# A change to a kernel

A Trainium2 kernel in raw Bass. Each change is traced through the code before it is run; then its result is given, and at the end why.

## The inputs

From the reference program:

~~~python
D_MODEL = 1024
BATCH = 1
SEQ = 256
DEPTH = 2
CHUNK = 64
HG_HEADS = 4
HG_DK = 128
HG_W = HG_HEADS * HG_DK
RET_HEADS = 4
RET_DK = 128
RET_DV = 256
RET_QK = RET_HEADS * RET_DK
RET_V = RET_HEADS * RET_DV
ML_HEADS = 4
ML_DK = 128
ML_DV = 256
ML_QK = ML_HEADS * ML_DK
ML_V = ML_HEADS * ML_DV
CONV_W = 4
D_FF = 4 * D_MODEL
EPS = 1e-6
GATE_CAP = 15.0
ROPE_BASE = 10000.0
N_EVEN = (DEPTH + 1) // 2
N_ODD = DEPTH // 2
EVEN_IN = 4 * HG_W + 2 * RET_QK + 2 * RET_V
EVEN_OUT = HG_W + RET_V
ODD_IN = 2 * ML_QK + 2 * ML_V + 2 * ML_HEADS
DEPTH_2 = 1
N_HEADS = 8
HEAD_DIM = 128
ATTN_WIDTH = N_HEADS * HEAD_DIM
CONV_WIDTH = 1024
CONV_K = 3
MOBA_BLOCK = 256
MOBA_TOPK = 3
Q_CHUNK = 8
N_BUCKETS = 32
MAX_DISTANCE = 128
IN_WIDTHS = (ATTN_WIDTH, ATTN_WIDTH, ATTN_WIDTH, ATTN_WIDTH,
             CONV_WIDTH, CONV_WIDTH, CONV_WIDTH, CONV_WIDTH,
             D_MODEL, D_MODEL)
IN_COLS = sum(IN_WIDTHS)
IN_OFFSETS = tuple(int(o) for o in np.cumsum(IN_WIDTHS)[:-1])
def setup_inputs(seed=0):
    out = dict(first_inputs(seed))
    for name, value in second_inputs(seed + 1).items():
        if name != "x":
            out[name + "_2"] = value
    return out
def setup_inputs(seed=0):
    import zlib
    import numpy as np
    out = dict(_drawn_inputs(seed))
    spreads = {}
    factors = {'hg_lower_bound': 2.934,
     'od_conv_b': 7.458,
     'norm_g_2': 8.0,
     'rel_bias_2': 64.0,
     'w_o_attn_2': 3.774}
    for name, (base, spread) in spreads.items():
        noise = np.random.default_rng([zlib.crc32(name.encode()), seed]).standard_normal(out[name].shape)
        drawn = base * np.exp(spread * noise) if base else spread * noise
        out[name] = __import__('jax').numpy.asarray(drawn.astype(out[name].dtype))
    for name, factor in factors.items():
        out[name] = (out[name] * factor).astype(out[name].dtype)
    return out
~~~

## The kernel

This version passes the check below. Parts that the changes do not touch are left out, as marked.

~~~python
from contextlib import ExitStack
import numpy as np
import concourse.bass as bass
from concourse import mybir
F32 = mybir.dt.float32
F32R = mybir.dt.float32r
U8 = mybir.dt.uint8
ALU = mybir.AluOpType
ACT = mybir.ActivationFunctionType
AX_X = mybir.AxisListType.X
P = 128
D = 1024
SEQ = 256
KT = D // P
TT = SEQ // P
CHUNK = 64
HEADS = 4
# ... lines 18 to 20 left out
ATT_HEADS = 8
# ... lines 22 to 25 left out
UCOLS = 256
# ... lines 27 to 38 left out
LEVELS = (64, 32, 16, 8, 4, 2, 1)
R_NORM = 0
R_LOWER = 64
R_HG, R_RET = 76, 77
# ... lines 43 to 50 stand in the diff
    half = P // 2
    inv = (f32(10000.0) ** (-np.arange(half, dtype=f32) / f32(half))).astype(f32)
# ... lines 53 to 72 left out
    masks = np.zeros((P, len(LEVELS) + 1, P), f32)
    i = np.arange(P)
    for n_level, m in enumerate(LEVELS):
        same = (i[:, None] // (2 * m)) == (i[None, :] // (2 * m))
        masks[:, n_level] = same & (i[:, None] % (2 * m) < m) & (i[None, :] % (2 * m) >= m)
# ... lines 78 to 83 stand in the diff
    def cols(w, c0, n, role):
        us.extend((A, w, c0 + UCOLS * i, role, i) for i in range(n // UCOLS))
    def rows(w, n, role):
        us.extend((B, w, 2 * P * i, role, i) for i in range(n // (2 * P)))
# ... lines 88 to 92 left out
    cols("ev_w_in", 3072, 1024, "rv")
    cols("ev_w_in", 4096, 1024, "rgate")
# ... lines 95 to 102 stand in the diff
    cols("w_in", 0, 1024, "aq")
    cols("w_in", 1024, 1024, "ak")
# ... lines 105 to 107 left out
        for role, c0 in (("cc", 5120), ("cx", 6144), ("cb", 4096), ("cg", 7168)):
# ... lines 109 to 112 left out
    rows("w_o_attn", 1024, "out5")
    rows("w_out", 1024, "out6")
# ... lines 115 to 122 stand in the diff
            us.extend(("B", f"mlp_w2_{layer}", 512 * (j - 1) + 2 * P * i, f"out{2 * layer + 1}", 2 * (j - 1) + i)
                      for i in range(2))
UNITS = weight_units()
NU = len(UNITS)
A_OF = {}
# ... lines 128 to 137 left out
EVAC = {"hf": "act", "hq": "act", "hi": "act", "rq": "dve", "rk": "dve", "rv": "act", "hgate": "act",
# ... lines 139 to 141 left out
FORM = {r: "F" for r in EVAC} | {"hi": "T", "rv": "T", "mv": "T", "av": "T"}
# ... lines 143 to 146 left out
def at(role, i=0):
    return next(u for u, it in enumerate(UNITS) if it[3] == role and it[4] == i)
def last_of(role):
    return max(u for u, it in enumerate(UNITS) if it[3] == role)
def build(nc, a, out):
    ctx = ExitStack()
    with ctx:
# ... lines 154 to 163 left out
        xT = place("xT", (P, KT, SEQ), F32)
        hh = place("hh", (P, KT, SEQ), F32R)
        hl = place("hl", (P, KT, SEQ), F32R)
# ... lines 167 to 171 left out
        work = place("work", (P, KT, SEQ), F32)
# ... lines 173 to 175 left out
        masks = place("masks", (P, 8, P), U8)
        bias = place("bias", (P, ATT_HEADS, SEQ), F32, masks_at - 7168)
        ident = place("ident", (P, P), F32)
        col1 = place("col1", (P, ROWS1), F32)
        col2 = place("col2", (P, ROWS2), F32)
        wg = place("wg", (P, KT, 8), F32)
        mod = place("mod", (P, 24), F32)
# ... lines 183 to 185 left out
        sd = place("sd", (P, 16), F32)
        rs = place("rs", (P, 16), F32)
# ... lines 188 to 199 left out
        gs = place("gs", (P, KT), F32)
# ... lines 201 to 203 left out
        PS = [ctx.enter_context(nc.psum_tensor(f"bank{i}", [P, 512], F32)) for i in range(8)]
        scratch_dram = nc.dram_tensor("bias_scratch", (ATT_HEADS, 384), F32, kind="Internal").ap()
# ... lines 206 to 217 stand in the diff
        block = ctx.enter_context(nc.Block())
        wf = work[:, :, :].rearrange("p k t -> p (k t)")
        ar = arena[:, :]
        def view(lo, *dims):
            v = ar[:, lo:lo + int(np.prod(dims))]
            if len(dims) == 1:
                return v
            if len(dims) == 2:
                return v.rearrange("p (a b) -> p a b", a=dims[0])
            return v.rearrange("p (a b c) -> p a b c", a=dims[0], b=dims[1])
        x_in = view(8192, TT, D)
        rows1, rows2 = ar[:, 10240:10368], ar[:, 10368:10496]
# ... lines 230 to 245 left out
        m_qk = view(0, 2 * HEADS, SEQ)
# ... lines 247 to 256 left out
        a_v, a_g = view(4096, TT, D), view(6144, KT, SEQ)
        c_y = view(8192, KT, SEQ)
# ... lines 259 to 271 stand in the diff
        def items_of(u):
# ... lines 273 to 276 left out
        def x_pairs(n):
            return X_ORDER if 1 <= n <= 4 else (0, 1, 2, 3)
        def x_tiles(n):
            return [2 * b + g for b in x_pairs(n) for g in range(2)]
        LATE = (1, 2, 3)
        x_row = {1: view(10240, SEQ), 2: tables[:, 384:384 + SEQ], 3: view(10240, SEQ)}
        def x_rms(n):
# ... lines 284 to 289 stand in the diff
            return sum(PHASE_KT[q] // 2 for q in range(p) if mlp_too or q not in (1, 3))
# ... lines 291 to 300 left out
        def flat2(t, i):
            return t[:, 2 * i:2 * i + 2, :].rearrange("p k t -> p (k t)")
# ... lines 303 to 323 left out
        def _(eng):
# ... lines 325 to 334 left out
            for u in range(NU):
                if u == 1:
                    eng.dma_start(g_lf, a["tbl"][:, T_MASKS:T_END]).then_inc(S["d_masks"], 16)
                if u == RING:
                    eng.dma_start(tables[:, :], a["tbl"][:, 0:T_CAUSAL]).then_inc(S["d_tables"], 16)
# ... lines 340 to 348 stand in the diff
                    eng.wait_ge(S["d_u"], 16)
                    src = scratch_dram
                    eng.dma_start(bias[:, :, :], bass.AP(tensor=src.tensor, offset=src.offset,
                                                         ap=[[1, P], [384, ATT_HEADS], [1, SEQ]])).then_inc(S["d_bias"], 16)
# ... lines 353 to 361 stand in the diff
                return eng.matmul(o, l, r, start=start, stop=stop, skip_group_check=True)
            def a_first(u, norm):
# ... lines 364 to 371 stand in the diff
                    both(w_hi, hh, k, first=j == 0)
# ... lines 373 to 379 left out
            def a_forward(u, between):
                role, i = UNITS[u][3:]
                w_hi, w_lo, o = slot(wh, u, "A"), slot(wl, u, "A"), bank(u)
                for g in range(2):
                    if g == 1 and between is not None:
                        between()
                    for k in range(KT):
                        first, last = k == 0, k == KT - 1
                        c = slice(g * P, (g + 1) * P)
                        if FORM[role] == "F":
                            dst = o[:, g * SEQ:(g + 1) * SEQ]
# ... lines 391 to 393 left out
                        else:
                            dst = o[:, g * UCOLS:(g + 1) * UCOLS]
# ... lines 396 to 405 left out
            def b_forward(u):
# ... lines 407 to 411 left out
                for g in range(KT):
                    c = slice(g * P, (g + 1) * P)
                    dst = acc_group(g)
# ... lines 415 to 421 left out
            def column_sums(stat_col, sq):
                for tt in range(TT):
                    m = mm(PS[2][:, stat_col + tt:stat_col + tt + 1], sq[:, tt * P:(tt + 1) * P], ones[:, :], True, True)
                return m
# ... lines 426 to 432 stand in the diff
                spread(PS[3][:, 0:P], rs[:, 0:1])
                spread(PS[3][:, P:2 * P], rs[:, 1:2]).then_inc(S["xbc"], 1)
            def prenorm(n):
                x_stats(n)
                x_spread(n)
            def postnorm(n):
# ... lines 439 to 442 left out
                spread(PS[3][:, 3 * P:4 * P], rs[:, 3:4]).then_inc(S["ybc"], 1)
            eng.wait_ge(S["d_small"], 16 * 5)
            eng.transpose(PS[2][:, 0:ROWS1], rows1[0:ROWS1, :], ident[0:ROWS1, 0:ROWS1])
            eng.transpose(PS[2][:, P:P + ROWS2], rows2[0:ROWS2, :], ident[0:ROWS2, 0:ROWS2])
# ... lines 447 to 461 stand in the diff
                if i >= 2:
# ... lines 463 to 480 left out
            def gated_out():
                eng.wait_ge(S["pred"], len(items))
                for h in range(HEADS):
                    dst = PS[2 + h // 2][:, (h % 2) * SEQ:(h % 2 + 1) * SEQ]
# ... lines 485 to 514 left out
            def gate_products():
                eng.wait_ge(S["d_wg"], 32)
                eng.wait_ge(S["h"], 3 * KT)
                for tt in range(TT):
                    for k in range(KT):
                        m = mm(PS[4][:, 8 * tt:8 * tt + 8], work[:, k, tt * P:(tt + 1) * P], wg[:, k, :],
                               k == 0, k == KT - 1)
                m.then_inc(S["gmm"], 1)
            def gate_cumsum():
                eng.wait_ge(S["gsp"], 1)
                eng.wait_ge(S["d_causal"], 16)
                o = PS[4]
                mm(o[:, 32:36], upper, glf[:, 0, :], True, True)
                mm(o[:, 36:40], ones[:, 0:1].broadcast_to([P, P]), glf[:, 0, :], True, False)
                mm(o[:, 36:40], upper, glf[:, 1, :], False, True).then_inc(S["gbm"], 1)
            def gate_rows():
                eng.wait_ge(S["g"], 1)
                for tt in range(TT):
                    m = eng.transpose(PS[7][0:HEADS, tt * P:(tt + 1) * P], gg[:, tt, :], ident[:, :])
                m.then_inc(S["gT"], 1)
            def gate_max():
# ... lines 536 to 539 left out
                for tt in range(TT):
                    m = eng.transpose(PS[7][:, 256 + 4 * tt:260 + 4 * tt], MT[:, tt * P:(tt + 1) * P],
# ... lines 542 to 548 stand in the diff
                mm(o[:, 0:SEQ], k[:, 0:P], q, True, True)
                mm(o[:, SEQ:SEQ + P], k[:, P:2 * P], q[:, P:2 * P], True, True).then_inc(S["msc"], 1)
# ... lines 551 to 585 left out
            def att_out(h):
                eng.wait_ge(S["pt"], h + 1)
                if h >= 2:
                    eng.wait_ge(S["aout_v"], h - 1)
                pt, o = wf[:, 768 + 384 * (h % 2):768 + 384 * (h % 2 + 1)], PS[6 + h % 2]
                mm(o[:, 0:SEQ], a_v[:, 0, h * P:(h + 1) * P], pt[:, 0:SEQ], True, False)
# ... lines 592 to 599 stand in the diff
                if kind != "C":
# ... lines 601 to 603 left out
                if kind == "A":
                    if A_OF[u] >= 2:
                        wait_evac(eng, A_UNITS[A_OF[u] - 2])
                    if u in PRENORM:
# ... lines 608 to 614 stand in the diff
                else:
# ... lines 616 to 641 left out
                if u == at("rgate", 3):
                    gated_out()
                    eng.wait_ge(S["rrs"], 1)
                    head_spread(lambda h: PS[5 + h // 2][:, (h % 2) * SEQ:(h % 2 + 1) * SEQ], rs[:, 8:16]).then_inc(S["rbc"], 1)
# ... lines 646 to 662 stand in the diff
                    eng.wait_ge(S["mev"], 8)
                    eng.wait_ge(S["fls"], 1)
                    head_sums(PS[7], lambda h, g: m_sq[:, h, g * SEQ:(g + 1) * SEQ], 2).then_inc(S["mst"], 1)
                for h in range(ATT_HEADS):
                    if u == a_unit(h):
                        att_scores(h)
                    if u == a_unit(h) + 3:
# ... lines 670 to 681 stand in the diff
        def _(eng):
# ... lines 683 to 687 left out
            def tt(o, x, y, op):
                return eng.tensor_tensor(o, x, y, op)
            def ts(o, x, c1, c2, op0, op1=ALU.bypass):
                return eng.tensor_scalar(o, x, c1, c2, op0, op1)
            def stt(o, x, c, y, op0, op1):
                return eng.scalar_tensor_tensor(out=o, in0=x, scalar=c, in1=y, op0=op0, op1=op1)
# ... lines 694 to 700 left out
            def mod_rows(u):
# ... lines 702 to 708 left out
                stt(o, w[:, KT - 1, :], cf[:, KT - 1:KT], o, ALU.mult, ALU.add).then_inc(S["lo_ada"], 1)
            def gain(n, g):
# ... lines 711 to 717 stand in the diff
                for j in range(1, 4):
                    eng.wait_ge(done, 4 * n + j + 1)
                    link(tt(first, first, pair_of(sq, order[j]), ALU.add))
                tt(first[:, 0:SEQ], first[:, 0:SEQ], first[:, SEQ:2 * SEQ], ALU.add).then_inc(out, 1)
# ... lines 722 to 724 left out
            def prenorm(n):
                if n in LATE:
                    for j, g in enumerate(x_tiles(n)):
                        if j % 4 == 0:
                            eng.wait_ge(S["x_pool"], 2 * (n - 1) + j // 4 + 1)
# ... lines 730 to 754 stand in the diff
                b = X_ORDER[j]
                eng.wait_ge(S["yg"], 4 * n + j + 1)
                tt(yg[:, 2 * b:2 * b + 2, :], yg[:, 2 * b:2 * b + 2, :],
                   PS[3][:, SEQ:2 * SEQ].unsqueeze(1).broadcast_to([P, 2, SEQ]), ALU.mult).then_inc(S["t"], 1)
# ... lines 759 to 776 left out
            tensor(col1[:, :], PS[2][:, 0:ROWS1]).then_inc(S["cols"], 1)
            tensor(col2[:, :], PS[2][:, P:P + ROWS2]).then_inc(S["cols"], 1)
            tensor(u_row[:, P - 1:P - 1 + SEQ], PS[3][0:ATT_HEADS, 0:SEQ]).then_inc(S["u"], 1)
            eng.wait_ge(S["cols"], 2)
            low = [col1[:, R_LOWER + HEADS * r:R_LOWER + HEADS * (r + 1)] for r in range(3)]
            link(tt(lbs[:, 2, :], low[0], low[1], ALU.max))
# ... lines 783 to 791 stand in the diff
            def rope(u):
                i, which = UNITS[u][4], 0 if UNITS[u][3] == "rq" else 1
                dst = r_qk[:, 2 * i:2 * i + 2, which, :]
                tmp = scr2[:, 2 + i % 2, :].rearrange("p (h t) -> p h t", h=2)
                ps = bank(u)[:, :].rearrange("p (h t) -> p h t", h=2)
                half = P // 2
# ... lines 798 to 803 left out
                tt(tmp[half:P], ps[0:half], both(sinT[0:half]), ALU.mult).then_inc(S["evac_dve"], 1)
                eng.wait_ge(S["evac_dve"], evac_value(u))
# ... lines 806 to 817 stand in the diff
                            m = ts(y, ps[:, g, :], w, col1[:, R_CONVB + c:R_CONVB + c + 1], ALU.mult, ALU.add)
# ... lines 819 to 838 left out
            def level_decays(i):
                half, lv = items[i]
# ... lines 841 to 927 left out
            def before(u):
# ... lines 929 to 938 left out
                if u == at("rgate", 3):
                    eng.wait_ge(S["rsd"], 1)
                    eng.reciprocal(rs[:, 8:16], sd[:, 8:16]).then_inc(S["rrs"], 1)
# ... lines 942 to 948 stand in the diff
                        m = stt(gz[:, t, :], PS[4][:, 8 * t:8 * t + 8], rs[:, t:t + 1], gzb[:, :], ALU.mult, ALU.add)
# ... lines 950 to 970 stand in the diff
                               ALU.subtract).then_inc(S["fls"], 1)
# ... lines 972 to 1000 left out
                for h in range(ATT_HEADS):
                    if u == a_unit(h) + 1:
# ... lines 1003 to 1010 stand in the diff
                s = u + AHEAD
# ... lines 1012 to 1112 left out
                        tensor(y_conv[:, 2 * b:2 * b + 2, :].rearrange("p k t -> p (k t)"), PS[4 + b][:, :]).then_inc(S["acc_free4"], 1)
# ... lines 1114 to 1118 left out
                if u == last_of("out5"):
                    for b in range(4):
                        wait_acc(eng, 5, b)
                        wait_evac(eng, at("ma", b))
                        pair = o_ma[:, 2 * b:2 * b + 2, :].rearrange("p k t -> p (k t)")
                        tt(pair, PS[4 + b][:, :], pair, ALU.mult).then_inc(S["acc_free5"], 1)
                        eng.wait_ge(S["acc_free5"], b + 1)
                        eng.wait_ge(S["mcm"], b + 1)
                        tt(pair, pair, o_mc[:, 2 * b:2 * b + 2, :].rearrange("p k t -> p (k t)"), ALU.add).then_inc(S["merged"], 1)
            for g in range(KT):
                if g % 2 == 0:
# ... lines 1130 to 1136 stand in the diff
                return eng.activation(o, x, f, **more)
            def high(u):
                eng.wait_ge(raw_sem[u % RING], 16 * (u // RING + 1))
                if u >= RING:
                    wait_used(eng, u - RING)
                eng.copy(wh[:, u % RING, :], raw[:, u % RING, :]).then_inc(S["hi"], 1)
# ... lines 1143 to 1158 stand in the diff
                    for j, g in enumerate(x_tiles(n)):
                        if j % 2 == 0:
# ... lines 1161 to 1180 stand in the diff
                    act(work[:, 2 * b:2 * b + 2, :].rearrange("p k t -> p (k t)"), PS[4 + b][:, :],
                        ACT.Square).then_inc(S["ysq"], 1)
# ... lines 1183 to 1206 left out
            def before(u):
                if u == at("rgate", 1):
                    eng.wait_ge(S["rout"], 4)
                    for h in range(HEADS):
                        eng.copy(r_o[:, h, :, :].rearrange("p a b -> p (a b)"), PS[4 + h][:, :]).then_inc(S["rev"], 1)
                        act(r_qk[:, h, :, :].rearrange("p a b -> p (a b)"), PS[4 + h][:, :], ACT.Square).then_inc(S["rev"], 1)
# ... lines 1213 to 1219 stand in the diff
                    act(glf[:, :, :], gz[:, :, 4:8], ACT.Exp, scale=-1.0).then_inc(S["gle"], 1)
# ... lines 1221 to 1227 stand in the diff
                        eng.wait_ge(S["warg"], h + 1)
                        act(m_w[:, h, :], m_w[:, h, :], ACT.Exp, scale=-1.0).then_inc(S["w"], 1)
# ... lines 1230 to 1243 left out
                for h in range(ATT_HEADS):
                    if u == a_unit(h) + 2:
                        eng.wait_ge(S["mxn"], h + 1)
                        o = wf[:, 384 * (h % 2):384 * (h % 2 + 1)]
                        act(o[:, 0:P], o[:, 0:P], ACT.Exp, bias=mx[:, h % 2, 0:1], accum_out=sm[:, h % 2, 0:1])
                        act(o[:, P:384], o[:, P:384], ACT.Exp, bias=mx[:, h % 2, 1:2],
# ... lines 1250 to 1257 stand in the diff
                    high(u + AHEAD)
# ... lines 1259 to 1269 left out
                pair = ps.rearrange("p (h t) -> p h t", h=2) if u in A_OF else None
# ... lines 1271 to 1280 left out
                elif role == "hgate":
                    act(g_gate[:, 512 * i:512 * (i + 1)], ps, ACT.Silu).then_inc(S["evac_act"], 1)
                elif role == "rgate":
                    if i == 0:
                        eng.wait_ge(S["d_u"], 16)
                    act(r_gate[:, 2 * i:2 * i + 2, :], pair, ACT.Silu).then_inc(S["evac_act"], 1)
                elif role == "mv":
                    for t in range(TT):
                        m = act(m_v[:, t, i * UCOLS:(i + 1) * UCOLS], pair[:, t, :], ACT.Copy, scale=rs[:, t:t + 1])
                    m.then_inc(S["evac_act"], 1)
                elif role == "mog":
# ... lines 1292 to 1310 left out
                elif role in ("up0", "up1"):
                    layer = 0 if role == "up0" else 1
                    c = slice(512 * (i % RING), 512 * (i % RING + 1))
                    eng.wait_ge(S["evac_dve"], evac_value(u))
                    act(wf[:, c], wf[:, c], ACT.Square).then_inc(S["sq"], 1)
                    eng.wait_ge(S["sq"], 16 * layer + i + 1)
                    if i >= RING:
                        wait_used(eng, at(f"out{2 * layer + 1}", i - RING))
# ... lines 1319 to 1325 stand in the diff
                    act(g_lf, g_b, ACT.Ln).then_inc(S["lf"], 1)
# ... lines 1327 to 1352 left out
                    y_high(5, i)
# ... lines 1354 to 1366 stand in the diff
                eng.wait_ge(raw_sem[u % RING], 16 * (u // RING + 1))
                eng.wait_ge(S["hi"], SPLIT_OF[u] + 1)
                if u >= RING:
                    wait_used(eng, u - RING)
# ... lines 1371 to 1376 stand in the diff
                    eng.tensor_tensor(hl[:, g, :], work[:, g, :], hh[:, g, :].bitcast(F32), ALU.subtract).then_inc(S["hl"], 1)
# ... lines 1378 to 1382 left out
            def y_low(p, i):
                eng.wait_ge(S["yh"], y_pairs_before(p, True) + i + 1)
                eng.tensor_tensor(flat2(yl, i), y_source(p, i), flat2(yh, i).bitcast(F32), ALU.subtract).then_inc(S["yl_pool"], 1)
# ... lines 1386 to 1393 stand in the diff
                    if items[j][1] != 7:
                        half = items[j][0]
# ... lines 1396 to 1422 left out
def kernel(**inputs):
# ... lines 1424 to 1427 left out
    def rows(*parts):
        return np.concatenate([np.ascontiguousarray(p).reshape(-1, P) for p in parts], 0)
    arrays = {
# ... lines 1431 to 1437 stand in the diff
        "mlp_w2_0": x["mlp_w2"][0], "mlp_w2_1": x["mlp_w2"][1], "w_ada": x["w_ada_2"][0], "w_in": x["w_in_2"][0],
# ... lines 1439 to 1448 left out
~~~

## The check

Each version is built for the chip and then run in the instruction-level simulator with its race detector on. The run must end, and the outputs must be finite and agree with the reference within bounds. A version can fail by a data race, a semaphore race, a deadlock, NaN or inf, wrong values, a read of memory that it has not written, or a refusal by the build. The simulator fills memory that was never written with NaN and refuses most reads of bytes that still belong to an earlier tile. The race detector takes semaphore waits and drains, with what follows from them, as order. Queue order serves between TensorE's matmuls and transposes, except in the row-tile case below; on another engine it does not order a compute instruction's write after an earlier compute instruction's read, whatever the distance. It also counts as data races, when nothing orders them, two engines on one PSUM bank and 32-partition quadrant, reads included; two matmuls from different row tiles of one tiling mode into one bank and quadrant; and two Pool instructions in which different Q7 cores both read or both write the same 16 partitions, the cores being counted from each operand's start partition. A wait on an engine's compute instruction covers its earlier compute instructions. Most reads of SBUF or PSUM bytes last written under another tensor's name are refused, padding included.

## Change 1, to the kernel above

~~~diff
--- before.py
+++ after.py
@@ -43,8 +43,8 @@
 R_CONVW, R_CONVB = 79, 111
 R_ML = 119
 ROWS1 = 121
-R2_C, R2_NORM, R2_BADA, R2_CONVW, R2_FINAL = 0, 8, 16, 40, 64
-ROWS2 = 72
+R2_C, R2_NORM, R2_BADA, R2_CONVW = 0, 8, 16, 40
+ROWS2 = 64
 def shape_tables():
     f32 = np.float32
     tbl = np.zeros((P, T_END), f32)
@@ -78,6 +78,7 @@
     masks[:, len(LEVELS)] = np.eye(P)
     tbl[:, T_MASKS:T_END] = masks.reshape(P, -1)
     return tbl
+QK_ORDER = (0, 2, 1, 3)
 def weight_units():
     A, B = "A", "B"
     us = []
@@ -95,8 +96,8 @@
     cols("ev_w_in", 1536, 512, "hgate")
     us.extend(("B", "ev_w_out", (512 + 2 * P * i) % 1536, "out0", i) for i in range(6))
     mlp(us, 0)
-    cols("od_w_in", 0, 1024, "mqk")
     cols("od_w_in", 1024, 1024, "mv")
+    us.extend((A, "od_w_in", UCOLS * QK_ORDER[i], "mqk", i) for i in range(4))
     cols("od_w_in", 2048, 1024, "mog")
     rows("od_w_out", 1024, "out2")
     mlp(us, 1)
@@ -115,8 +116,8 @@
     return us
 def mlp(us, layer):
     for j in range(9):
-        if 1 <= j < 7:
-            us.append(("C", "w_ada", UCOLS * (6 * layer + j - 1), "ada", 6 * layer + j - 1))
+        if 2 <= j < 8:
+            us.append(("C", "w_ada", UCOLS * (6 * layer + j - 2), "ada", 6 * layer + j - 2))
         if j < 8:
             us.extend(("A", f"mlp_w1_{layer}", 512 * j + UCOLS * i, f"up{layer}", 2 * j + i) for i in range(2))
         if j >= 1:
@@ -206,12 +207,12 @@
         names = (
             "raw0 raw1 raw2 raw3 hi lo_dve lo_pool used evac_act evac_dve "
             "d_x d_small d_tables d_causal d_wg d_u d_bias d_out "
-            "const d_masks masks cols colsT xin xcopy step_dve lo_ada mod x_dve x_pool yg "
+            "const d_masks masks cols colsT xin xcopy_dve xcopy_act x0_ssq step_dve lo_ada mod x_dve x_pool yg "
             "xsq xsum ysum xstat xsd xrs xbc h h_part hh hl ysq ystat ysd yrs ybc t x_last acc "
             "low lowe c_act f lf k_hg b diff e q k smm pred hout hev hsq hst hsd hrs hbc "
             "rope rmm rdec rout rev rst rsd rrs rbc y_src yh yl_pool yl_dve sq "
             "conv og gmm gz gcap gsp gbm g gT M Mb fls fl warg w msc ms mout mev mst mvar msd mc mbc qk "
-            "u asc lg mxn gle aexp p tr pt aout aout_v mcm merged acc_free4 acc_free5 fin_mm fin"
+            "u asc lg mxn gle aexp p tr pt aout aout_v mcm merged acc_free4 acc_free5 d_gain fin_mm fin_ssq fin_sum fin_g fin_sd fin_rs fin_dve fin_act"
         ).split()
         S = {n: ctx.enter_context(nc.semaphore("s_" + n)) for n in names}
         raw_sem = [S["raw0"], S["raw1"], S["raw2"], S["raw3"]]
@@ -259,13 +260,14 @@
         c_u, c_t = view(10240, 512), view(10752, 512)
         o_ma, o_mc = view(0, KT, SEQ), view(2048, KT, SEQ)
         y_conv = c_y
-        fin_t = view(0, TT, D)
+        fin_t, fin_gain = view(0, TT, D), view(4096, D)
         yg = view(0, KT, SEQ)
         xsq = view(2048, KT, SEQ)
+        xsq_rows = view(2048, TT, D)
         items = [(half, lv) for half in range(2) for lv in range(9)]
         def mod_part(i):
             return view(4096 + UCOLS * (i % 2), UCOLS)
-        PRENORM = {at("hf"): 0, at("up0"): 1, at("mqk"): 2, at("up1"): 3, at("aq"): 4}
+        PRENORM = {at("hf"): 0, at("up0"): 1, at("mv"): 2, at("up1"): 3, at("aq"): 4}
         ITEM_UNITS = [at("hi", 1) + n for n, c in enumerate((1, 1, 1, 1, 1, 2, 2, 2, 2, 2, 2, 1)) for _ in range(c)]
         assert len(ITEM_UNITS) == len(items)
         SCAN_END = ITEM_UNITS[-1]
@@ -284,6 +286,8 @@
             return x_row[n].unsqueeze(1).broadcast_to([P, 2, SEQ])
         def a_unit(h):
             return at("cc") - 1 + (3 * h) // 2
+        def fin_bank(t, half):
+            return PS[2 * t + half]
         def acc_group(g):
             return PS[4 + g // 2][:, (g % 2) * SEQ:(g % 2 + 1) * SEQ]
         def y_pairs_before(p, mlp_too):
@@ -340,9 +344,12 @@
                     eng.dma_start(wg[:, :, :],
                                   a["od_w_in"][:, 3072:3080].rearrange("(k p) c -> p k c", p=P)).then_inc(S["d_wg"], 16)
                     eng.dma_start(gzb[:, :], a["gate_b"].broadcast_to([P, 8])).then_inc(S["d_wg"], 16)
-                if u == at("mqk"):
+                if u == at("mv"):
                     eng.wait_ge(S["y_src"], 6)
                     eng.dma_start(tables[:, 0:384], a["tbl"][:, T_CAUSAL:T_CAUSAL + 384]).then_inc(S["d_causal"], 16)
+                if u == at("out5"):
+                    eng.wait_ge(S["aout"], ATT_HEADS)
+                    eng.dma_start(fin_gain, a["final_gain"].broadcast_to([P, D])).then_inc(S["d_gain"], 16)
                 if u == at("aq"):
                     eng.wait_ge(S["warg"], HEADS)
                     eng.wait_ge(S["gbm"], 1)
@@ -353,9 +360,10 @@
                 if u >= RING:
                     wait_low(eng, u - RING)
                 eng.dma_start(slot(raw, u, UNITS[u][0]), unit_src(u)).then_inc(raw_sem[u % RING], 16)
-            eng.wait_ge(S["fin"], 4)
-            eng.dma_start(out.rearrange("(t p) d -> p t d", p=P), fin_t).then_inc(S["d_out"], 16)
-            eng.wait_ge(S["d_out"], 16)
+            for t, done in enumerate((S["fin_dve"], S["fin_act"])):
+                eng.wait_ge(done, 2)
+                eng.dma_start(out[t * P:(t + 1) * P, :], fin_t[:, t, :]).then_inc(S["d_out"], 16)
+            eng.wait_ge(S["d_out"], 32)
         @block.tensor
         def _(eng):
             def mm(o, l, r, start, stop):
@@ -364,8 +372,11 @@
                 w_hi, w_lo, o = slot(wh, u, "A"), slot(wl, u, "A"), bank(u)
                 def both(w, h, k, first=False, last=False):
                     for g in range(2):
-                        m = mm(o[:, g * SEQ:(g + 1) * SEQ], w[:, k, g * P:(g + 1) * P], h[:, k, :],
-                               first and g == 0, last)
+                        c, dst = slice(g * P, (g + 1) * P), o[:, g * SEQ:(g + 1) * SEQ]
+                        if FORM[UNITS[u][3]] == "F":
+                            m = mm(dst, w[:, k, c], h[:, k, :], first and g == 0, last)
+                        else:
+                            m = mm(dst, h[:, k, c], w[:, k, :], first and g == 0, last)
                     return m
                 for j, k in enumerate(x_tiles(norm)):
                     eng.wait_ge(S["hh"], KT * norm + j + 1)
@@ -426,7 +437,7 @@
             def spread(dst, col):
                 return mm(dst, col.broadcast_to([P, P]), ident[:, :], True, True)
             def x_stats(n):
-                eng.wait_ge(S["xsum"], n + 1)
+                eng.wait_ge(S["xsum"], n)
                 column_sums(0, xsq[:, x_tiles(n)[0], :]).then_inc(S["xstat"], 1)
             def x_spread(n):
                 eng.wait_ge(S["xrs"], n + 1)
@@ -447,15 +458,16 @@
             mm(PS[3][0:ATT_HEADS, 0:SEQ], rel_in, onehot, True, True).then_inc(S["colsT"], 1)
             eng.wait_ge(S["d_x"], 16)
             for g in range(KT):
+                if g == 6:
+                    eng.wait_ge(S["cols"], 2)
+                    eng.wait_ge(S["u"], 1)
+                    x_spread(0)
                 for tt in range(TT):
                     m = eng.transpose(PS[4 + g // 2][:, (g % 2) * SEQ + tt * P:(g % 2) * SEQ + (tt + 1) * P],
                                       x_in[:, tt, g * P:(g + 1) * P], ident[:, :])
                 if g % 2 == 1:
                     m.then_inc(S["xin"], 1)
             eng.wait_ge(S["const"], 2)
-            eng.wait_ge(S["cols"], 2)
-            eng.wait_ge(S["u"], 1)
-            prenorm(0)
             def level_scores(i):
                 half, lv = items[i]
                 dst = PS[2 + i % 2]
@@ -542,7 +554,7 @@
                                       ident[0:HEADS, 0:HEADS])
                 m.then_inc(S["Mb"], 1)
             def ml_scores(h):
-                eng.wait_ge(S["qk"], 4)
+                eng.wait_ge(S["qk"], 2 if h < 2 else 4)
                 if h >= 2:
                     eng.wait_ge(S["ms"], h - 1)
                 q, k, o = m_qk[:, h, :], m_qk[:, HEADS + h, :], PS[2 + h % 2]
@@ -592,8 +604,8 @@
                 mm(o[:, P:2 * P], a_v[:, 1, h * P:(h + 1) * P], pt[:, SEQ:SEQ + P], False, True).then_inc(S["aout"], 1)
             for u in range(NU):
                 kind, _, _, role, i = UNITS[u]
-                if role in ("up0", "mqk", "up1", "aq") and i == 0:
-                    n = ("up0", "mqk", "up1", "aq").index(role)
+                if role in ("up0", "mv", "up1", "aq") and i == 0:
+                    n = ("up0", "mv", "up1", "aq").index(role)
                     postnorm(n)
                     if n + 1 not in LATE:
                         prenorm(n + 1)
@@ -608,7 +620,7 @@
                         a_first(u, PRENORM[u])
                     else:
                         a_forward(u, {at("mog", 3): ml_spread, at("hgate", 1): hg_spread,
-                                      at("up0", 1): lambda: x_spread(1), at("mqk", 1): lambda: x_spread(2),
+                                      at("up0", 1): lambda: x_spread(1), at("mv", 1): lambda: x_spread(2),
                                       at("up1", 1): lambda: x_spread(3)}.get(u))
                 elif kind == "C":
                     mod_sums(u)
@@ -646,17 +658,18 @@
                 if u == at("hgate"):
                     eng.wait_ge(S["hsq"], 1)
                     head_sums(PS[4], lambda h, g: g_sq[:, h * SEQ:(h + 1) * SEQ], 1).then_inc(S["hst"], 1)
+                if u == at("mv", 1):
+                    gate_products()
+                if u == at("mv", 3):
+                    gate_cumsum()
                 if u == at("mqk"):
-                    gate_products()
+                    gate_rows()
                 if u == at("mqk", 1):
-                    gate_cumsum()
-                if u == at("mqk", 2):
-                    gate_rows()
-                if u == at("mqk", 3):
                     gate_max()
                 for h in range(HEADS):
-                    if u == at("mv", h):
+                    if u == at("mqk", 3) + h // 2:
                         ml_scores(h)
+                for h in range(HEADS):
                     if u == at("mog", h // 2):
                         ml_out(h)
                 if u == at("mog", 2):
@@ -670,12 +683,11 @@
                         att_turn(h)
                     if u == a_unit(h) + 4:
                         att_out(h)
-            prenorm(5)
             for g in range(KT):
-                eng.wait_ge(S["h"], 5 * KT + g + 1)
+                eng.wait_ge(S["x_last"], g + 1)
                 for tt in range(TT):
-                    m = eng.transpose(PS[4 + 2 * tt + g // 4][:, (g % 4) * P:(g % 4 + 1) * P],
-                                      work[:, g, tt * P:(tt + 1) * P], ident[:, :])
+                    m = eng.transpose(fin_bank(tt, g // 4)[:, (g % 4) * P:(g % 4 + 1) * P],
+                                      xT[:, g, tt * P:(tt + 1) * P], ident[:, :])
                 if g % 4 == 3:
                     m.then_inc(S["fin_mm"], 1)
         @block.vector
@@ -711,7 +723,7 @@
                 if n < 4:
                     c = R_NORM + 32 * (n // 2) + 16 * (n % 2) + g
                     return col1[:, c:c + 1]
-                return gs[:, g:g + 1] if n == 4 else col2[:, R2_FINAL + g:R2_FINAL + g + 1]
+                return gs[:, g:g + 1]
             def fold(sq, order, done, n, out):
                 first = pair_of(sq, order[0])
                 eng.wait_ge(done, 4 * n + 1)
@@ -730,25 +742,25 @@
                         if j % 4 == 2:
                             eng.wait_ge(S["x_dve"], 2 * (n - 1) + j // 4 + 1)
                         ts(work[:, g, :], xT[:, g, :], gain(n, g), None, ALU.mult).then_inc(S["h"], 1)
-                    fold(xsq, x_pairs(n), S["xsq"], n, S["xsum"])
+                    fold(xsq, x_pairs(n), S["xsq"], n - 1, S["xsum"])
                     return
-                fold(xsq, x_pairs(n), S["xsq"], n, S["xsum"])
+                if n != 0:
+                    fold(xsq, x_pairs(n), S["xsq"], n - 1, S["xsum"])
                 x_root(n)
+                if n == 0:
+                    eng.wait_ge(S["xcopy_dve"], 2)
                 eng.wait_ge(S["xbc"], n + 1)
                 for j, g in enumerate(x_tiles(n)):
-                    m = stt(work[:, g, :], xT[:, g, :], gain(n, g), PS[3][:, 0:SEQ], ALU.mult, ALU.mult)
-                    if n != 4:
-                        m.then_inc(S["h"], 1)
-                        continue
-                    m.then_inc(S["h_part"], 1)
-                    if j >= 1:
-                        shift(j - 1)
+                    if n == 0 and g % 2 == 0 and g >= 4:
+                        eng.wait_ge(S["xcopy_act"], g // 2 - 1)
+                    stt(work[:, g, :], xT[:, g, :], gain(n, g), PS[3][:, 0:SEQ], ALU.mult, ALU.mult).then_inc(
+                        S["h"] if n == 0 else S["h_part"], 1)
                 if n == 4:
-                    shift(KT - 1)
-            def shift(j):
-                g = x_tiles(4)[j]
-                eng.wait_ge(S["h_part"], j + 1)
-                ts(work[:, g, :], work[:, g, :], mod[:, g:g + 1], None, ALU.add).then_inc(S["h"], 1)
+                    for j, g in enumerate(x_tiles(n)):
+                        eng.wait_ge(S["h_part"], j + 1)
+                        eng.wait_ge(S["hh"], KT * n + j + 1)
+                        stt(hl[:, g, :], work[:, g, :], mod[:, g:g + 1], hh[:, g, :].bitcast(F32), ALU.add,
+                            ALU.subtract).then_inc(S["hl"], 1)
             def pair_of(t, b):
                 return t[:, 2 * b:2 * b + 2, :].rearrange("p k t -> p (k t)")
             def scale_y(n, j):
@@ -783,9 +795,9 @@
             link(tt(lbs[:, 2, :], lbs[:, 2, :], low[2], ALU.max))
             for r in range(3):
                 tt(lb[:, r, :], low[r], lbs[:, 2, :], ALU.subtract).then_inc(S["low"], 1)
-            for b in range(4):
+            for b in range(2):
                 eng.wait_ge(S["xin"], b + 1)
-                tensor(xT[:, 2 * b:2 * b + 2, :], PS[4 + b][:, :].rearrange("p (k t) -> p k t", k=2)).then_inc(S["xcopy"], 1)
+                tensor(xT[:, 2 * b:2 * b + 2, :], PS[4 + b][:, :].rearrange("p (k t) -> p k t", k=2)).then_inc(S["xcopy_dve"], 1)
             prenorm(0)
             eng.wait_ge(S["d_masks"], 16)
             tensor(masks[:, :, :].rearrange("p l t -> p (l t)"), g_lf).then_inc(S["masks"], 1)
@@ -806,12 +818,13 @@
                 tt(dst, dst, tmp, ALU.add).then_inc(S["rope"], 1)
             def conv_taps(u):
                 i = UNITS[u][4]
+                pair = QK_ORDER[i]
                 ps = m_raw[:, i % 2, :, :]
                 tt(ps, bank(u)[:, :].rearrange("p (h t) -> p h t", h=2), x_rms(2), ALU.mult).then_inc(S["evac_dve"], 1)
                 eng.wait_ge(S["evac_dve"], evac_value(u))
                 for j in range(4):
                     for g in range(2):
-                        c = 2 * i + g
+                        c = 2 * pair + g
                         w = col1[:, R_CONVW + 8 * (3 - j) + c:R_CONVW + 8 * (3 - j) + c + 1]
                         y = m_qk[:, c, :]
                         if j == 0:
@@ -942,7 +955,7 @@
                 if u == at("hgate", 1):
                     eng.wait_ge(S["hsd"], 1)
                     eng.reciprocal(rs[:, 0:8], sd[:, 0:8]).then_inc(S["hrs"], 1)
-                if u == at("mqk", 1):
+                if u == at("mv", 2):
                     eng.wait_ge(S["gmm"], 1)
                     eng.wait_ge(S["d_wg"], 32)
                     for t in range(TT):
@@ -950,21 +963,21 @@
                     m.then_inc(S["gz"], 1)
                     eng.wait_ge(S["gcap"], 1)
                     ts(gz[:, :, :], gcap[:, :, :], CAP, None, ALU.mult).then_inc(S["gz"], 1)
-                if u == at("mqk", 2):
+                if u == at("mqk"):
                     eng.wait_ge(S["gbm"], 1)
                     tt(gg[:, :, :], gz[:, :, 0:4], PS[4][:, 32:40].rearrange("p (t j) -> p t j", t=2), ALU.add)
                     tensor(gB[:, :, :], PS[4][:, 32:40].rearrange("p (t j) -> p t j", t=2)).then_inc(S["g"], 1)
-                if u == at("mqk", 3):
+                if u == at("mqk", 1):
                     eng.wait_ge(S["gT"], 1)
                     link(tensor(gT, PS[7][0:HEADS, 0:SEQ]))
                     eng.tensor_tensor_scan(MT, gT, gT, 0.0, ALU.max, ALU.max).then_inc(S["M"], 1)
                 for h in range(HEADS):
-                    if u == at("mv", h) + 1:
+                    if u == at("mog", h // 2):
                         eng.wait_ge(S["msc"], h + 1)
                         eng.wait_ge(S["w"], h + 1)
                         stt(m_s[:, h, :], PS[2 + h % 2][:, 0:384], QK_SCALE, m_w[:, h, :], ALU.mult,
                             ALU.mult).then_inc(S["ms"], 1)
-                    if u == at("mv", h):
+                    if u == at("mqk", 2 + h // 2):
                         if h == 0:
                             eng.wait_ge(S["Mb"], 1)
                             tt(gm[:, :, :], gB[:, :, :], PS[7][:, 256:264].rearrange("p (t j) -> p t j", t=2),
@@ -1003,8 +1016,8 @@
                         att_logits(h)
             for u in range(-AHEAD, NU):
                 role, i = UNITS[u][3:] if u >= 0 else ("", 0)
-                if role in ("up0", "mqk", "up1", "aq") and i == 0:
-                    n = ("up0", "mqk", "up1", "aq").index(role)
+                if role in ("up0", "mv", "up1", "aq") and i == 0:
+                    n = ("up0", "mv", "up1", "aq").index(role)
                     postnorm(n)
                     prenorm(n + 1)
                 before(u)
@@ -1130,7 +1143,20 @@
                     wait_acc(eng, 6, g // 2)
                 stt(xT[:, g, :], acc_group(g), mod[:, 2 * KT + g:2 * KT + g + 1], xT[:, g, :], ALU.mult,
                     ALU.add).then_inc(S["x_last"], 1)
-            prenorm(5)
+            eng.wait_ge(S["d_gain"], 16)
+            for half in range(2):
+                eng.wait_ge(S["fin_mm"], half + 1)
+                c = slice(512 * half, 512 * (half + 1))
+                for t in range(TT):
+                    tt(fin_t[:, t, c], fin_bank(t, half)[:, :], fin_gain[:, c], ALU.mult).then_inc(S["fin_g"], 1)
+            eng.wait_ge(S["fin_ssq"], 4)
+            tt(sd[:, 8:10], sd[:, 4:6], sd[:, 6:8], ALU.add).then_inc(S["fin_sum"], 1)
+            eng.wait_ge(S["fin_sd"], 1)
+            eng.reciprocal(rs[:, 8:10], sd[:, 10:12]).then_inc(S["fin_rs"], 1)
+            eng.wait_ge(S["fin_rs"], 1)
+            for half in range(2):
+                c = slice(512 * half, 512 * (half + 1))
+                ts(fin_t[:, 0, c], fin_t[:, 0, c], rs[:, 8:9], None, ALU.mult).then_inc(S["fin_dve"], 1)
         @block.scalar
         def _(eng):
             def act(o, x, f, **more):
@@ -1143,16 +1169,12 @@
             def root(o, stat, n):
                 return act(o, stat, ACT.Sqrt, scale=1.0 / n, bias=eps[:, 0:1])
             def wait_x(n, j):
-                if n == 0:
-                    eng.wait_ge(S["xcopy"], j + 1)
-                elif n == 5:
-                    eng.wait_ge(S["x_last"], 2 * j + 2)
-                elif j % 2 == 0:
+                if j % 2 == 0:
                     eng.wait_ge(S["x_pool"], 2 * (n - 1) + j // 2 + 1)
                 else:
                     eng.wait_ge(S["x_dve"], 2 * (n - 1) + j // 2 + 1)
             def x_root(n):
-                eng.wait_ge(S["xstat"], n + 1)
+                eng.wait_ge(S["xstat"], n)
                 root(sd[:, 0:2], PS[2][:, 0:2], D).then_inc(S["xsd"], 1)
             def prenorm(n):
                 if n in LATE:
@@ -1161,20 +1183,31 @@
                             wait_x(n, j // 2)
                         c = R_NORM + 32 * (n // 2) + 16 * (n % 2) + g
                         act(hh[:, g, :], xT[:, g, :], ACT.Copy, scale=col1[:, c:c + 1]).then_inc(S["hh"], 1)
+                if n == 0:
+                    eng.wait_ge(S["d_x"], 16)
+                    for t in range(TT):
+                        act(xsq_rows[:, t, :], x_in[:, t, :], ACT.Square,
+                            accum_out=sd[:, 4 + t:5 + t]).then_inc(S["x0_ssq"], 1)
+                    eng.wait_ge(S["x0_ssq"], 2)
+                    root(sd[:, 0:2], sd[:, 4:6], D).then_inc(S["xsd"], 1)
+                    for b in (2, 3):
+                        eng.wait_ge(S["xin"], b + 1)
+                        eng.copy(flat2(xT, b), PS[4 + b][:, :]).then_inc(S["xcopy_act"], 1)
+                    high(0)
+                    for g in range(KT):
+                        eng.wait_ge(S["h"], g + 1)
+                        eng.copy(hh[:, g, :], work[:, g, :]).then_inc(S["hh"], 1)
+                    high(1)
+                    return
                 for j, b in enumerate(x_pairs(n)):
                     wait_x(n, j)
                     act(flat2(xsq, b), flat2(xT, b), ACT.Square).then_inc(S["xsq"], 1)
                 if n in LATE:
                     return
-                if n == 0:
-                    high(0)
                 x_root(n)
-                if n == 0:
-                    high(1)
-                if n < 5:
-                    for j, g in enumerate(x_tiles(n)):
-                        eng.wait_ge(S["h"], KT * n + j + 1)
-                        eng.copy(hh[:, g, :], work[:, g, :]).then_inc(S["hh"], 1)
+                for j, g in enumerate(x_tiles(n)):
+                    eng.wait_ge(S["h_part"], j + 1)
+                    act(hh[:, g, :], work[:, g, :], ACT.Identity, bias=mod[:, g:g + 1]).then_inc(S["hh"], 1)
             def postnorm(n):
                 for b in range(4):
                     wait_acc(eng, n, b)
@@ -1213,7 +1246,7 @@
                 if u == at("rgate", 3):
                     eng.wait_ge(S["rst"], 1)
                     root(sd[:, 8:16], PS[4][:, 0:8], RET_DV).then_inc(S["rsd"], 1)
-                if u == at("mqk", 1):
+                if u == at("mv", 2):
                     eng.wait_ge(S["gz"], 1)
                     act(gcap[:, :, :], gz[:, :, :], ACT.Tanh, scale=1.0 / CAP).then_inc(S["gcap"], 1)
                     eng.wait_ge(S["gz"], 2)
@@ -1221,7 +1254,7 @@
                     eng.wait_ge(S["gle"], 1)
                     act(glf[:, :, :], glf[:, :, :], ACT.Ln, bias=ones[:, 0:1]).then_inc(S["gsp"], 1)
                 for h in range(HEADS):
-                    if u == at("mv", h):
+                    if u == at("mqk", 2 + h // 2):
                         if h == 0:
                             eng.wait_ge(S["fls"], 1)
                             act(gm[:, :, :], gm[:, :, :], ACT.Exp).then_inc(S["fl"], 1)
@@ -1250,8 +1283,8 @@
                             accum_out=sm[:, h % 2, 1:2]).then_inc(S["aexp"], 1)
             for u in range(-AHEAD, NU):
                 role, i = UNITS[u][3:] if u >= 0 else ("", 0)
-                if role in ("up0", "mqk", "up1", "aq") and i == 0:
-                    n = ("up0", "mqk", "up1", "aq").index(role)
+                if role in ("up0", "mv", "up1", "aq") and i == 0:
+                    n = ("up0", "mv", "up1", "aq").index(role)
                     postnorm(n)
                     prenorm(n + 1)
                 if u + AHEAD in SPLIT_OF and u + AHEAD >= 2:
@@ -1319,7 +1352,8 @@
                     eng.copy(flat2(yh, i % RING), wf[:, c]).then_inc(S["yh"], 1)
                 elif role == "mqk":
                     eng.wait_ge(S["conv"], i + 1)
-                    act(m_qk[:, 2 * i:2 * i + 2, :], m_qk[:, 2 * i:2 * i + 2, :], ACT.Silu).then_inc(S["qk"], 1)
+                    c = slice(2 * QK_ORDER[i], 2 * QK_ORDER[i] + 2)
+                    act(m_qk[:, c, :], m_qk[:, c, :], ACT.Silu).then_inc(S["qk"], 1)
                 if u == at("hf", 1):
                     eng.wait_ge(S["f"], 1)
                     eng.wait_ge(S["masks"], 1)
@@ -1354,13 +1388,18 @@
                 if u == last_of("out5"):
                     for j in range(4):
                         y_high(6, j)
-            prenorm(5)
-            for b in range(4):
-                tt_, k = b // 2, b % 2
-                eng.wait_ge(S["fin_mm"], k + 1)
-            for tt_ in range(TT):
-                for k in range(2):
-                    eng.copy(fin_t[:, tt_, 512 * k:512 * (k + 1)], PS[4 + 2 * tt_ + k][:, :]).then_inc(S["fin"], 1)
+            for half in range(2):
+                eng.wait_ge(S["fin_mm"], half + 1)
+                for t in range(TT):
+                    act(xsq_rows[:, t, 512 * half:512 * (half + 1)], fin_bank(t, half)[:, :], ACT.Square,
+                        accum_out=sd[:, 4 + 2 * half + t:5 + 2 * half + t]).then_inc(S["fin_ssq"], 1)
+            eng.wait_ge(S["fin_sum"], 1)
+            root(sd[:, 10:12], sd[:, 8:10], D).then_inc(S["fin_sd"], 1)
+            eng.wait_ge(S["fin_rs"], 1)
+            eng.wait_ge(S["fin_g"], 4)
+            for half in range(2):
+                c = slice(512 * half, 512 * (half + 1))
+                act(fin_t[:, 1, c], fin_t[:, 1, c], ACT.Copy, scale=rs[:, 9:10]).then_inc(S["fin_act"], 1)
         @block.gpsimd
         def _(eng):
             def split(u):
@@ -1371,6 +1410,8 @@
                 eng.tensor_tensor(wl[:, u % RING, :], raw[:, u % RING, :], wh[:, u % RING, :].bitcast(F32),
                                   ALU.subtract).then_inc(S["lo_pool"], 1)
             def prenorm(n):
+                if n == 4:
+                    return
                 for j, g in enumerate(x_tiles(n)):
                     eng.wait_ge(S["h"], KT * n + j + 1)
                     eng.wait_ge(S["hh"], KT * n + j + 1)
@@ -1386,8 +1427,8 @@
             prenorm(0)
             for u in range(-AHEAD, NU):
                 role, i = UNITS[u][3:] if u >= 0 else ("", 0)
-                if role in ("up0", "mqk", "up1", "aq") and i == 0:
-                    n = ("up0", "mqk", "up1", "aq").index(role)
+                if role in ("up0", "mv", "up1", "aq") and i == 0:
+                    n = ("up0", "mv", "up1", "aq").index(role)
                     postnorm(n)
                     prenorm(n + 1)
                 for j in items_of(u):
@@ -1431,7 +1472,8 @@
         "x": x["x"][0], "tbl": tbl,
         "rows1": rows(x["norm_g"], x["hg_lower_bound"], x["ev_hg_norm_g"], x["ev_ret_norm_g"], x["od_conv_w"],
                       x["od_conv_b"], x["od_ml_norm_g"]),
-        "rows2": rows(x["c_2"], x["norm_g_2"], x["b_ada_2"], x["conv_w_2"], x["final_g_2"]),
+        "rows2": rows(x["c_2"], x["norm_g_2"], x["b_ada_2"], x["conv_w_2"]),
+        "final_gain": x["final_g_2"].reshape(1, D),
         "rel_bias": x["rel_bias_2"], "gate_b": x["od_gate_b"].reshape(1, 8),
         "ev_w_in": x["ev_w_in"][0], "ev_w_out": x["ev_w_out"][0], "od_w_in": x["od_w_in"][0],
         "od_w_out": x["od_w_out"][0], "mlp_w1_0": x["mlp_w1"][0], "mlp_w1_1": x["mlp_w1"][1],
~~~

### Trace

**Step 1. Hunks, in order.**
- Constants: `R2_FINAL` goes and ROWS2 becomes 64. `QK_ORDER = (0, 2, 1, 3)` is new.
- Units: "mv" precedes "mqk", "mqk" is permuted, and ada units shift by one j.
- Semaphores: `xcopy` splits in two. `x0_ssq`, `d_gain` and the `fin_*` set are added, and `fin` loses its uses.
- Views: `fin_gain` at 4096..5120, `xsq_rows` at 2048..4096. `PRENORM` moves to mv. `fin_bank(t, half)` = PS[2t+half].
- Sync queue: causal DMA at mv, gain DMA at out5, two output DMAs.
- TensorE: token-major form in `a_first`; `x_stats` waits `n`; `x_spread(0)` inside the input transposes; gate and score slots move; the final transposes read xT into PS[0..3].
- VectorE: `gain`, `prenorm`, two xT copies, conv pair, slots, new ending.
- ScalarE: `prenorm(0)` from x_in rows, Identity for n=4, slots, new ending.
- Pool: `prenorm(4)` returns. Host: `final_gain`.

**Step 2. Start-up: can TensorE, VectorE and ScalarE block one another?** TensorE transposes g=0..5 (xin reaches 3), then at g=6 waits cols 2, u 1 and xrs 1. VectorE needs xin 1 and 2 for b=0,1, already raised, then goes to `x_root(0)`, fed by ScalarE's `xsd`. ScalarE reaches that root after `d_x` and its own `x0_ssq` 2, before it asks for xin 3. So xrs rises, the spread runs, and g=6,7 raise xin to 4. ScalarE copies PS[6], PS[7]. VectorE waits `xcopy_act` 1 at g=4 and 2 at g=6, and `xcopy_dve` 2 covers the first four tiles. No cycle. The banks are PS[4],PS[5] for VectorE and PS[6],PS[7] for ScalarE, so none is shared.

**Step 3. Is `eps` written before the first root?** The root formerly waited `xstat`, which TensorE raised after `const` 2. Now `root(sd[:, 0:2], sd[:, 4:6], D)` follows only `d_x` and `x0_ssq`. The writer of `eps`, and any earlier ScalarE wait on `const`, lie in left-out lines. This stays open and carries no verdict.

**Step 4. Shifted counts.** `xsq` now begins at n=1: the fold waits 4(n−1)+j+1, so 1..4 at n=1 and 13..16 at n=4. `x_stats(1)` waits xsum 1, `x_root(1)` on ScalarE waits xstat 1. `h` gets 8 from each of n=0..3, so `gate_products` at 3*KT = 24 still means n=2 done. All agree.

**Step 5. n=4 hand-over.** VectorE raises `h_part` 1..8. ScalarE waits j+1 and writes hh with `bias=mod[:, g:g + 1]`. VectorE waits `hh` 32+j+1, then writes hl as (work+mod)−hh. Pool skips n=4, so `hl` goes from 32 to 40 by VectorE alone. VectorE's old shift read mod too, and ScalarE's wait on `h_part` covers VectorE's earlier work. The operands are SBUF, and the arithmetic equals the old sum.

**Step 6. The mv/mqk order.** `a_first` for "T" uses h[:, k, c] as stationary and w[:, k, :] as moving, giving 256 columns per half, which fits bank(u). The gate chain runs: products at mv1, gz at mv2, cumsum at mv3, g and rows at mqk0, M and max at mqk1, Mb read at mqk2. Each producer precedes its consumer. QK_ORDER gives q0,q1 then k0,k1, so qk 2 suffices for heads 0 and 1. `ml_scores(0..1)` sits at mqk3, `(2..3)` at mog0, where `ms` 1 and 2 come from VectorE's `before(mog0)`, itself needing only msc 1 and 2. No cycle.

Does ScalarE's mv0 evacuation read `rs[:, t:t + 1]` after VectorE wrote it for n=2? The printed branch has no wait of its own; the common preamble is left out. That stays undecided.

**Step 7. The ending, by bank.** TensorE waits x_last g+1 and transposes into PS[2tt + g//4]. After g=3, PS[0] and PS[2] are full and `fin_mm` is 1; after g=7, PS[1] and PS[3] are full and it is 2.

VectorE, after `d_gain` 16, runs for half 0, `wait_ge(fin_mm, 1)`:
`tt(fin_t[:, t, c], fin_bank(t, half)[:, :], fin_gain[:, c], ALU.mult)`, reading PS[0], PS[2], then PS[1], PS[3].

ScalarE, after the same `fin_mm` 1, runs
`act(xsq_rows[...], fin_bank(t, half)[:, :], ACT.Square, accum_out=...)`, reading PS[0], PS[2], then PS[1], PS[3].

Is there any wait between the two readers of PS[0]? VectorE's next wait on ScalarE is `fin_ssq` 4, placed after all four of its multiplies. ScalarE's wait on VectorE is `fin_g` 4, placed after all four squares, behind `fin_sum`. Neither precedes a read. `d_gain` comes from the sync queue, which waits `aout`, not `fin_ssq`. So the two reads of PS[0], all 128 partitions, are unordered, as are those of PS[1], PS[2] and PS[3].

Both only read, so does it matter? The Trainium skill's PSUM page says every pairing of two different engines on one bank and quadrant collides, ScalarE-read with VectorE-read included, and that the readers mostly get wrong data. The check likewise counts reads. The old ending had ScalarE alone copy the banks out, so this sharing is new.

**Step 8. The rest of the ending.** Columns 4+2·half+t give 4,5,6,7; sd[4:6]+sd[6:8] sums each token, and `fin_sd`, `fin_rs` order the root and reciprocal. ScalarE's token-1 scaling waits `fin_g` 4; VectorE's token-0 scaling follows its own multiplies behind waits on `fin_sum`'s consumers. The output DMAs wait `fin_dve` 2 and `fin_act` 2, then `d_out` 32. No deadlock appears here.

**Step 9. Weighing.** The double PSUM read is present on every schedule, since no wait separates the pair. The eps and rs questions rest on unprinted lines and would also be ordering faults. The orderings traced show no cycle or refusal before it. The forecast is a data race: VectorE and ScalarE reading the same final banks.

Verdict before the run: it fails with a data race (chance of passing: 5 in 100).

### Result

The version failed with a data race.

~~~text
RaceCondition: Single-core race (core 0)
WRITE(rs_73) without proper synchronization with prior op READ(rs_73) which is Activation instruction #218, but this WRITE is only synchronized with Activation instructions through #217.
Prior Instruction I-11275 : ACT Activation wait:S[s_used]>=65 out=[dt.float32@arena_60_set+2048:[[11264, 128], [1, 256]]] in=[dt.float32@bank0_set:[[512, 128], [1, 256]], 0, dt.float32@rs_73_set:[[16, 128], [1, 1]], 0] func=ActivationFunctionType.Copy 
Current Instruction I-9865 : DVE Reciprocal wait:S[s_xsd]>=3 out=[dt.float32@rs_73_set:[[16, 128], [1, 2]]] in=[dt.float32@sd_72_set:[[16, 128], [1, 2]]]  update:S[s_xrs]++1
~~~

## Trying a fix

The message's prior instruction, I-11275, is ScalarE's `Copy` from bank0 with an `rs` column as scale: the first `mv` evacuation, which Step 6 left undecided. The current one, I-9865, is VectorE's reciprocal into two `rs` columns after `xsd` 3; with one increment per norm from n=0, that is n=2. It raises `xrs` to 3. Putting `mv` first after that norm lets ScalarE read `rs` before this write, hence unscaled by n=2. The write is synchronized through #217 only, so it does not depend on #218: ScalarE can wait `xrs` 3 in the `mv` branch, directly ahead of the reader. The ending lacks a cross-engine wait too: Step 7's pair reads the same four banks unordered. Waiting `fin_g` 2·half+t+1 before each square orders each pair.

~~~diff
--- before.py
+++ after.py
@@ -1319,4 +1319,5 @@
                     act(r_gate[:, 2 * i:2 * i + 2, :], pair, ACT.Silu).then_inc(S["evac_act"], 1)
                 elif role == "mv":
+                    eng.wait_ge(S["xrs"], 3)
                     for t in range(TT):
                         m = act(m_v[:, t, i * UCOLS:(i + 1) * UCOLS], pair[:, t, :], ACT.Copy, scale=rs[:, t:t + 1])
@@ -1392,4 +1393,5 @@
                 eng.wait_ge(S["fin_mm"], half + 1)
                 for t in range(TT):
+                    eng.wait_ge(S["fin_g"], 2 * half + t + 1)
                     act(xsq_rows[:, t, 512 * half:512 * (half + 1)], fin_bank(t, half)[:, :], ACT.Square,
                         accum_out=sd[:, 4 + 2 * half + t:5 + 2 * half + t]).then_inc(S["fin_ssq"], 1)
~~~

With `xrs` 3 the scale is read after n=2's reciprocal, which needs nothing from the waiting copy, so no cycle arises. The `fin_g` waits follow VectorE's own order of multiplies, and those wait only for `d_gain` and `fin_mm`, so the ending cannot block. The remaining risk is a fault beyond the first stop, in unprinted users of PS[0] to PS[3] or of the moved `mv` and `mqk` slots. A pass is more likely than not. Chance of passing: 77 in 100.

The patched version passed the check.

The run confirms that with both hunks the check passes; neither hunk was tested alone, and the patched version was not run on a chip. The `xrs` wait cures the stale scale. The `fin_g` waits give up an overlap: the two engines no longer read one final bank together, though they may read different ones. VectorE waiting `fin_ssq` before each multiply would serve too. That n=2 raises `xrs` to 3 rests partly on left-out lines.

## Why change 1 failed

The rule, from the message and the code: a reader on another engine needs a wait on the writer, or on something ordered after the write's completion, such as a later compute instruction of the writer's engine.

Before the change `mqk` came first. ScalarE waited `conv`, which VectorE raised in `conv_taps` after reading `x_rms(2)`, likely built from that reciprocal, so a later `mv` evacuation was covered. `at("mv", 1)` holds `x_spread(2)`, so unit 0's matmuls do not supply the wait.

The Trainium skill says that engines run in parallel and synchronise only through semaphores, so on a chip the read could take n=1's scale and spoil values.

The ending has its own rule, from the skill's PSUM page and the check: two engines that read one bank and quadrant need an order as well. The old ending had ScalarE alone read the final banks.

The trace in hindsight. The forecast outcome, a data race, was right, but the run stopped at another fault. Step 9's "VectorE and ScalarE reading the same final banks" is not the pair reported; that pair is `rs`, met at n=2, far earlier. Step 6 raised that question and left it "undecided"; the message settles it. Step 6 is also wrong that VectorE's `before(mog0)` needs only `msc` 1 and 2: the printed code waits `w` h+1 as well. ScalarE raises `w` 1 and 2 in its slot at `mqk` unit 2, so the step's finding of no cycle is not upset.

Steps 7 and 9's bank pairing stands by the code: four unordered reads on each side. No run reached it unmended, so it was never reported; the patched version orders each pair by `fin_g`. Step 3's `eps` doubt rested on left-out lines; the patched version passes with no printed line touching it.

To carry over. When a change moves a unit to the front of a phase, check each operand it reads, per-partition scales included, for a wait that is ordered after the write by another engine, since the old order may have supplied that wait through an earlier unit.
